# A change to a kernel

A Trainium2 kernel in raw Bass. Each change is traced through the code before it is run; then its result is given, and at the end why.

## The inputs

From the reference program:

~~~python
D_MODEL = 1024
BATCH = 1
SEQ = 256
DEPTH = 4
N_MIXERS = 3
HEAD_DIM = 64
RMS_EPS = 1e-6
NSA_HEADS = 16
NSA_GROUPS = 4
NSA_REP = NSA_HEADS // NSA_GROUPS
NSA_KV = NSA_GROUPS * HEAD_DIM
CMP_BLOCK = 32
CMP_STRIDE = 16
CMP_HIDDEN = 256
SLC_BLOCK = 64
SLC_TOPK = 16
WINDOW = 512
WIN_QBLOCK = 128
NSA_Q_CHUNK = 64
NSA_IN = NSA_HEADS * HEAD_DIM + 6 * NSA_KV + 3 * NSA_HEADS
NSA_SPLITS = [NSA_HEADS * HEAD_DIM + i * NSA_KV for i in range(7)]
MOBA_HEADS = 16
MOBA_BLOCK = 256
MOBA_TOPK = 3
MOBA_Q_CHUNK = 32
CONV_WIDTH = 3
D_FF = -(-8 * D_MODEL // (3 * 256)) * 256
DEPTH_2 = 2
MEM_LEN = 256
N_MIXERS_2 = 2
N_LAYERS_A = (DEPTH_2 + 1) // 2
N_LAYERS_B = DEPTH_2 // 2
MEM_HEADS = 4
MEM_HEAD_DIM = 128
MEM_W = MEM_HEADS * MEM_HEAD_DIM
CHUNK = 128
A_WIDTH = D_MODEL
A_GROUPS = 8
A_GROUP_DIM = A_WIDTH // A_GROUPS
MLA_HEADS = 8
Q_LORA = 512
KV_LORA = 256
NOPE_DIM = 128
ROPE_DIM = 64
V_DIM = 128
QK_DIM = NOPE_DIM + ROPE_DIM
ROPE_BASE = 10000.0
Q_BLOCK = 128
def setup_inputs(seed=0):
    out = dict(first_inputs(seed))
    for name, value in second_inputs(seed + 1).items():
        if name != "x":
            out[name + "_2"] = value
    return out
def setup_inputs(seed=0):
    import zlib
    import numpy as np
    out = dict(_drawn_inputs(seed))
    spreads = {}
    factors = {'mem_norm_g_2': 3.344,
     'mem_qn_g_2': 4.887,
     'mem_kn_g_2': 3.466,
     'a_ln_b_2': 2.711,
     'b_q_norm_g_2': 3.79,
     'b_qn_g_2': 3.256,
     'b_kn_g_2': 5.362,
     'moe_b_group_2': 3.065,
     'moe_b_expert_2': 3.12}
    for name, (base, spread) in spreads.items():
        noise = np.random.default_rng([zlib.crc32(name.encode()), seed]).standard_normal(out[name].shape)
        drawn = base * np.exp(spread * noise) if base else spread * noise
        out[name] = __import__('jax').numpy.asarray(drawn.astype(out[name].dtype))
    for name, factor in factors.items():
        out[name] = (out[name] * factor).astype(out[name].dtype)
    return out
~~~

## The kernel

This version passes the check below. Parts that the changes do not touch are left out, as marked.

~~~python
import math
from contextlib import ExitStack
import concourse.bass as bass
import numpy as np
from concourse import mybir
from concourse.alu_op_type import AluOpType as ALU
F32 = mybir.dt.float32
F32R = mybir.dt.float32r
BF16 = mybir.dt.bfloat16
I32 = mybir.dt.int32
ACT = mybir.ActivationFunctionType
AX = mybir.AxisListType.X
P = 128
T = 2
S = T * P
D = 1024
KD = D // P
PIECE = 2048
RING = 3
LOOKAHEAD = 2
FF = 256
# ... lines 22 to 29 left out
MEM_H, MEM_D = 4, 128
# ... lines 31 to 40 left out
class Tally:
    def __init__(self):
        self.piece = 0
        self.fill = 0
        self.at = 0
# ... lines 46 to 54 left out
        self.norm = 0
# ... lines 56 to 60 left out
        self.unit = 0
# ... lines 62 to 71 left out
    def splits(self, k):
        return self.split_base + k // 2 + (2 if self.single and k else 1)
# ... lines 74 to 78 left out
def build(nc, a, out):
    ctx = ExitStack()
    with ctx:
        def sb(name, shape, dt=F32):
            return ctx.enter_context(nc.sbuf_tensor(name, shape, dt))
        def sem(name):
            return ctx.enter_context(nc.semaphore(name))
        bank = [ctx.enter_context(nc.psum_tensor(f"bank{i}", [P, 512], F32)) for i in range(8)]
        raw = sb("raw", [P, RING, PIECE])
        head = sb("head", [P, RING, PIECE], F32R)
        tail = sb("tail", [P, RING, PIECE], F32R)
        h = sb("h", [P, T, D])
        at_z = -(-nc.sbuf_base // 32) * 32
        z = sb("z", [P, T, 3072])
        side = sb("side", [P, T, 2048])
        o = z[:, :, 0:1536]
        at_x = -(-nc.sbuf_base // 32) * 32
        xh = sb("xh", [P, 12, S], F32R)
        xl = sb("xl", [P, 12, S], F32R)
        at_qT = -(-nc.sbuf_base // 32) * 32
        qT = sb("qT", [P, 8, S])
        at_kT = -(-nc.sbuf_base // 32) * 32
        kT = sb("kT", [P, 16, S])
        q_odd = {"nsa": kT[:, 0:8, :], "moba": kT[:, 8:16, :]}
        def over_tile(name, shape, at, dt=F32R):
            return nc.alloc_sbuf_tensor_at(name, shape, dt, offset=at)
        slot_xh = over_tile("slot_xh", [P, 2, KD, P], at_z)
        slot_xl = over_tile("slot_xl", [P, 2, KD, P], at_z + 4 * 2 * D)
        pick = over_tile("pick", [P, T, SLOTS], at_qT)
        pickT = over_tile("pickT", [P, SLOTS // P, S], at_qT + 4 * T * SLOTS)
        row_h = over_tile("row_h", [P, T, KD, P], at_kT)
        row_l = over_tile("row_l", [P, T, KD, P], at_kT + 4 * T * D)
        more_probs = over_tile("more_probs", [P, 1024], at_x + 4 * 8 * S, F32)
        probT_slots = over_tile("probT_slots", [P, 1024], at_x + 4 * (12 + 8) * S, F32)
        strips_h = over_tile("strips_h", [P, 8, 2, STRIPS], at_kT)
        strips_l = over_tile("strips_l", [P, 8, 2, STRIPS], at_kT + 4 * 16 * STRIPS)
        rope_tmp = over_tile("rope_tmp", [P, 2 * S], at_x + 4 * 2 * S, F32)
        rope_odd = over_tile("rope_odd", [P, 4, S], at_x + 4 * 4 * S, F32)
        key_pairs = over_tile("key_pairs", [P, 2, NCMP + S], at_kT + 4 * 8 * S, F32)
        mqT = sb("mqT", [P, MEM_H, S])
        mkT = sb("mkT", [P, MEM_H, S])
        mv = sb("mv", [P, T, 512])
        prob = sb("prob", [P, 4, S])
        prob_slots = [prob[:, :, :].rearrange("p a b -> p (a b)"), more_probs[:, :]]
        sil = prob[:, 0:2, :]
        actb = prob[:, 2:4, :]
# ... lines 125 to 130 stand in the diff
        mem = z[:, :, D:2 * D]
        ident = sb("ident", [P, P])
        causal = sb("causal", [P, 3 * P], BF16)
        causal_up = sb("causal_up", [P, 3 * P], BF16)
# ... lines 135 to 162 left out
        rstd = sb("rstd", [P, 64])
# ... lines 164 to 243 left out
        split_tail = sem("split_tail")
        squares = sem("squares")
        variance = sem("variance")
        rstd_ready = sem("rstd_ready")
        head_var = sem("head_var")
        head_rstd = sem("head_rstd")
        h_ready = sem("h_ready")
        output_ready = sem("output_ready")
# ... lines 252 to 257 stand in the diff
        max_ready = sem("max_ready")
        prob_ready = sem("prob_ready")
        probT_ready = sem("probT_ready")
# ... lines 261 to 362 left out
        def over(ap, shape, *at):
            for k in at:
                ap = ap.unsqueeze(k)
            return ap.broadcast_to(shape)
# ... lines 367 to 382 left out
        def walk(e):
# ... lines 384 to 438 left out
            for i in range(2):
# ... lines 440 to 482 left out
                else:
                    e["prep"](lambda t, k: o_src(t, 8 + k), 4, None, "o", first=8)
                    e["gemm_out"](w_out, 12, begun=1)
# ... lines 486 to 491 stand in the diff
            return (0, 1) if n < WHOLE else (tile_of(n),)
        def jobs_before(n):
            return 2 * n if n < WHOLE else WHOLE + n
# ... lines 495 to 584 left out
        def flips_of_pairs(src, col, dst, n, first=0):
# ... lines 586 to 631 left out
        def plan_in(w, k0, K, chunks, dst, gelu=False, back=1, defer=False, between=None, pick=None, at={}):
# ... lines 633 to 664 left out
        def _(sp):
# ... lines 666 to 670 left out
            def gemm_in(w, k0, K, chunks, dst, gelu=False, back=1, defer=False, between=None, pick=None, at={}):
                kp = min(K, 4)
                m = kp // 2
                for c0, width in chunks:
                    for k in range(0, K, kp):
                        slot = raw_at(c.piece)[:, 0:kp * width].rearrange("p (k n) -> p k n", k=kp)
                        if pick:
                            slot = slot.rearrange("p k (n x) -> p k n x", x=P)
# ... lines 679 to 683 left out
                        else:
                            sp.dma_start(slot[:, 0:2], src[:, 0:2]).then_inc(first_loaded, 16)
                            load(0, [slot[:, 2], slot[:, 3]], [src[:, 2], src[:, 3]])
                        c.piece += 1
            def gemm_out(w, K, first=0, between=None, begun=None, tiles=None, at={}):
                for k in range(0, K, 2):
                    slot = raw_at(c.piece).rearrange("p (k n) -> p k n", k=2)
# ... lines 691 to 694 left out
            def glu(units, up, down, loaded=None, ahead=None, between=nothing):
                def gate_up_piece(u, k0, slot):
                    to = raw[:, slot, :].rearrange("p (k g n) -> p k g n", k=4, g=2)
                    for w in range(2):
                        sp.dma_start(to[:, :, w, :], up(u, w, k0).rearrange("(k p) n -> p k n", p=P))\
                            .then_inc(piece_loaded[slot], 16)
                def down_piece(u, slot):
                    to = raw[:, slot, :].rearrange("p (k n) -> p k n", k=2)
                    for j in range(2):
                        sp.dma_start(to[:, j, :], down(u, j)).then_inc(piece_loaded[slot], 16)
# ... lines 705 to 724 left out
            def nsa_compress(j):
# ... lines 726 to 731 left out
                for name in ("nsa_cmp_k_w1", "nsa_cmp_v_w1"):
                    w = a[name][j].rearrange("(j p) n -> p j n", p=P)
                    for b in range(2):
                        slot = raw_at(c.piece).rearrange("p (k n) -> p k n", k=8)
# ... lines 736 to 761 left out
            def load_memory():
# ... lines 763 to 766 left out
                for dst, src in ((final_gain, a["norm_final"].rearrange("(o n) -> o n", o=1)),
                                 (ln_gain, a["a_ln_g_2"]), (ln_bias, a["a_ln_b_2"])):
                    sp.dma_start(dst, src.broadcast_to([P, D])).then_inc(wide_loaded, 16)
            def moe(i):
                expert = {0: 0}
                def gate_up_piece(n, half):
                    to = raw_at(c.piece).rearrange("p (w k n) -> p w k n", w=2, k=4)
                    rows = "(k p) n -> p k n" if n < WHOLE else "(p k) n -> p k n"
                    if n == 1 and not half:
                        wait(sp, tail_made, raw_last[c.piece] + 1)
                        for hf, ready in enumerate((half_loaded, piece_loaded[raw_slot[c.piece]])):
                            for w, name in enumerate(("moe_w_gate_2", "moe_w_up_2")):
                                sp.dma_start(half_of(c.piece, hf)[:, w],
                                             a[name][i, expert[n]].rearrange(rows, k=KD)[:, 2 * hf:2 * hf + 2, :]).then_inc(ready, 16)
                        c.piece += 1
                        return
                    if n == 2 and not half:
                        sp.wait_ge(half_head, i + 1)
                    load(c.piece, [to[:, w, :, :] for w in range(2)],
                         [a[name][i, expert[n]].rearrange(rows, k=KD)[:, 4 * half:4 * half + 4, :]
                          for name in ("moe_w_gate_2", "moe_w_up_2")])
                    c.piece += 1
                def down_piece(n):
                    to = raw_at(c.piece).rearrange("p (j n) -> p j n", j=2)
                    load(c.piece, [to[:, j, :] for j in range(2)],
                         [a["moe_w_down_2"][i, expert[n], j * P:(j + 1) * P, :] for j in range(2)])
                    c.piece += 1
# ... lines 794 to 811 left out
            wait(sp, h_ready, c.h - 2)
            sp.dma_start(out_rows[:, :, 0:512], h[:, :, 0:512]).then_inc(stored, 16)
            for t in range(T):
                wait(sp, h_ready, c.h - 1 + t)
# ... lines 816 to 818 left out
        def _(pe):
            c = Tally()
            def setup():
                pe.wait_ge(consts_made, 1)
                pe.wait_ge(early_rows_loaded, 16 * 2)
                nc.tensor.transpose(bank[0][:, 0:EARLY], rows[0:EARLY, 0, :], ident[0:EARLY, 0:EARLY]).then_inc(gains_banked, 1)
            def late_setup():
                pe.wait_ge(rows_loaded, 16 * 13)
                nc.tensor.transpose(bank[7][:, 0:124], rows[0:124, 0, :], ident[0:124, 0:124])
                nc.tensor.transpose(bank[7][:, 128:216], rows[0:88, 1, :], ident[0:88, 0:88]).then_inc(gains_banked, 1)
# ... lines 829 to 842 left out
            def prep(src, K, gain, source, first=0, part=None):
# ... lines 844 to 860 left out
                for k0, n in parts(fills_of(K, gain, first), part):
                    if source == "x" and k0 == 4:
                        pe.wait_ge(x_rest_loaded, 16)
                    if source == "h":
                        pe.wait_ge(h_ready, c.h - (2 if k0 < 4 and c.halves else 0))
# ... lines 866 to 869 left out
            def three(y, x0, x1, cols, start, stop):
                nc.tensor.matmul(y, x0, cols(head), start=start, stop=False)
                nc.tensor.matmul(y, x0, cols(tail), start=False, stop=False)
                return nc.tensor.matmul(y, x1, cols(head), start=False, stop=stop)
            def chunk_bank_free():
                if c.sums:
                    pe.wait_ge(h_ready, c.sums[0])
# ... lines 877 to 881 left out
            def chunk_piece(k0, K, k, width, rows=range(4), at={}):
# ... lines 883 to 889 left out
                for kk in rows[0:kp]:
# ... lines 891 to 895 left out
                    if x % 2 == 0 or c.single and x == 1:
                        pe.wait_ge(split_tail, c.splits(x))
# ... lines 898 to 925 left out
            def out_half(k, t, last, splits, rows=range(2)):
                pe.wait_ge(split_tail, c.split_base + splits)
# ... lines 928 to 942 left out
            def gemm_out(w, K, first=0, between=None, begun=None, tiles=None, at={}):
# ... lines 944 to 947 left out
                elif tiles:
                    pe.wait_ge(split_tail, c.split_base + 2)
                for k in range(0 if begun is None else 4, K, 2):
                    pe.wait_ge(split_tail, c.split_base + k // 2 + 1)
                    pe.wait_ge(tail_made, c.piece + 1)
                    s = c.piece % RING
                    final = k == K - 2
# ... lines 955 to 961 left out
                    for i, (kk, t, hf) in enumerate(order):
# ... lines 963 to 966 left out
                        ins = three(bank[2 * t + hf][:, :], xh[:, x, t * P:(t + 1) * P],
                                    xl[:, x, t * P:(t + 1) * P],
                                    lambda r: r[:, s, kk * 1024 + hf * 512:kk * 1024 + hf * 512 + 512],
                                    k + kk == 0, k + kk == K - 1)
                        if final and kk == 1 and i < 7:
# ... lines 972 to 976 left out
                    if k // 2 in at:
                        at[k // 2]()
                c.h += 4
# ... lines 980 to 1002 stand in the diff
                        order = [(j, t, hf) for t, hf in sum_order(ahead) for j in range(2)]
                    for i, (j, t, hf) in enumerate(order):
                        x0, x1 = xh[:, k0 + j, t * P:(t + 1) * P], xl[:, k0 + j, t * P:(t + 1) * P]
                        y = bank[2 * t + hf][:, :]
                        at = j * 1024 + hf * 512
                        nc.tensor.matmul(y, x0, head[:, slot, at:at + 512], start=first and j == 0,
                                         stop=False, skip_group_check=True)
                        nc.tensor.matmul(y, x0, tail[:, slot, at:at + 512], start=False,
                                         stop=False, skip_group_check=True)
                        ins = nc.tensor.matmul(y, x1, head[:, slot, at:at + 512], start=False,
# ... lines 1013 to 1047 stand in the diff
                down_piece(c.piece % RING, False, True)
                c.piece += 1
                c.unit += units
                if ahead:
# ... lines 1052 to 1054 left out
            def flips(todo):
                for blocks, dst, m, scale in todo:
# ... lines 1057 to 1317 left out
            def moe(i):
                v0, c0 = c.unit, c.piece
                y0 = 8 * i
                def logits(k0):
                    pe.wait_ge(router_split, 1)
                    for k in range(k0, k0 + KD // 2):
                        pe.wait_ge(split_tail, c.splits(k))
# ... lines 1325 to 1391 left out
                def gate_up_piece(n, half, beside={}):
                    if n == 1 and not half:
                        pe.wait_ge(half_tail, i + 1)
                    else:
                        pe.wait_ge(tail_made, c.piece + 1)
                    r = c.piece % RING
                    for kk in range(4):
                        k = 4 * half + kk
                        if n == 1 and k == 2:
                            pe.wait_ge(tail_made, c.piece + 1)
                        if n in (WHOLE, last_of(1) + 1):
                            pe.wait_ge(slot_tails, 2 * KD * i + gathered(tile_of(n) // 2, k))
                        for s in tiles_of(n):
                            x0, x1 = [x[:, k, s * P:(s + 1) * P] for x in (xh, xl)] if n < WHOLE else slot_x(s, k)
                            ins = three(bank[gate_up_bank(n) + spot(n, s)][:, :].rearrange("p (w n) -> p w n", w=2),
                                        x0, x1,
                                        lambda x: x[:, r, :].rearrange("p (w k n) -> p k w n", w=2, k=4)[:, kk],
                                        k == 0, k == KD - 1)
                            if kk == 3 and s == tiles_of(n)[-1]:
                                ins.then_inc(piece_used, 1)
                            if (s, kk) in beside:
                                beside[s, kk]()
                    c.piece += 1
                def flip_of(t):
                    pe.wait_ge(gated, 2 * v0 + t + 1)
                    for j in range(2):
                        ins = nc.tensor.transpose(bank[6 - t][:, j * P:(j + 1) * P], actb[:, t, j * P:(j + 1) * P], ident[:, :])
                    ins.then_inc(gatedT, 1)
                def first_down(t, beside=None):
                    pe.wait_ge(gated_tail, 2 * v0 + t + 1)
# ... lines 1422 to 1453 left out
                def flip(n):
                    if n < WHOLE:
                        pe.wait_ge(gated, 2 * v0 + jobs_before(n + 1))
                        for j in range(2):
                            for t in range(T):
                                ins = nc.tensor.transpose(bank[6][:, j * S + t * P:j * S + (t + 1) * P],
                                                          actb[:, t, j * P:(j + 1) * P], ident[:, :])
                        ins.then_inc(gatedT, 2)
                    else:
                        b = spot(n, 0)
                        pe.wait_ge(gated, 2 * v0 + jobs_before(n) + 1)
                        for j in range(2):
                            ins = nc.tensor.transpose(bank[6 + b][:, j * P:(j + 1) * P], actb[:, b, j * P:(j + 1) * P],
                                                      ident[:, :])
                        ins.then_inc(gatedT, 1)
                def down_piece(n, beside=None):
                    pe.wait_ge(gated_tail, 2 * v0 + jobs_before(n + 1))
                    pe.wait_ge(tail_made, c.piece + 1)
                    if n == WHOLE:
                        pe.wait_ge(whole_added, T * i + 1)
                    elif n == last_of(0) + 1:
                        pe.wait_ge(pick_copied, i + 1)
                    elif n == last_of(1) + 1:
                        pe.wait_ge(y_tail, y0 + 2)
                    elif n == last_of(2) + 1:
                        pe.wait_ge(y_tail, y0 + 4)
                    firsts = (0,) + tuple(last_of(s) + 1 for s in range(-1, 3))
                    lasts = tuple(last_of(s) for s in range(-1, 4))
                    r = c.piece % RING
                    for j in range(2):
                        for s in tiles_of(n):
                            b = spot(n, s)
                            x0, x1 = ah[:, j, b * P:(b + 1) * P], al[:, j, b * P:(b + 1) * P]
                            for hf in range(2):
                                y = bank[2 * (s % 2) + hf][:, :]
                                at = j * D + hf * 512
                                nc.tensor.matmul(y, x0, head[:, r, at:at + 512], start=(n in firsts and j == 0),
                                                 stop=False, skip_group_check=True)
                                nc.tensor.matmul(y, x0, tail[:, r, at:at + 512], start=False, stop=False,
                                                 skip_group_check=True)
                                ins = nc.tensor.matmul(y, x1, head[:, r, at:at + 512], start=False,
                                                       stop=(n in lasts and j == 1), skip_group_check=True)
                        if j == 0 and beside:
                            beside()
                    ins.then_inc(piece_used, 1)
                    c.piece += 1
# ... lines 1500 to 1518 left out
                for n in range(1, N_EXPERT):
                    if n > 1:
                        pe.wait_ge(gated, 2 * v0 + jobs_before(n if n <= WHOLE else n - 1))
# ... lines 1522 to 1553 left out
        def _(act):
            c = Tally()
            def make_head(n, width):
                act.wait_ge(piece_loaded[raw_slot[n]], 32 * raw_turn[n])
                wait(act, piece_used, n - RING + 1)
                nc.scalar.activation(head[:, n % RING, 0:width], raw_at(n)[:, 0:width], ACT.Copy).then_inc(head_made, 1)
# ... lines 1560 to 1582 left out
            def setup():
# ... lines 1584 to 1587 left out
                nc.scalar.activation(gT[:, 0:EARLY], bank[0][:, 0:EARLY], ACT.Copy).then_inc(gains_ready, 1)
                act.wait_ge(gains_ready, 1)
            def late_setup():
                act.wait_ge(gains_banked, 2)
                nc.scalar.activation(gT[:, EARLY:124], bank[7][:, EARLY:124], ACT.Copy)
                nc.scalar.activation(rT[:, 0:88], bank[7][:, 128:216], ACT.Copy).then_inc(gains_ready, 1)
            def last_setup(n):
                act.wait_ge(small_loaded, 16 * 13)
                nc.scalar.activation(wrh, wr[:, :, :, :], ACT.Copy).then_inc(router_heads, 1)
                act.wait_ge(angles_ready, 1)
                nc.scalar.activation(sinb[:, :, :], ang[:, 0, :, :], ACT.Sin)
                nc.scalar.activation(cosb[:, :, :], ang[:, 0, :, :], ACT.Sin, scale=0.5).then_inc(sines_ready, 1)
            def prep(src, K, gain, source, first=0, part=None):
# ... lines 1601 to 1604 left out
                for k0, n in parts(fills_of(K, gain, first), part):
# ... lines 1606 to 1611 left out
                    else:
                        for i in range(n):
                            g = gain + k0 + i
                            ins = nc.scalar.activation(xh[:, x + i, :], b[:, i * S:(i + 1) * S], ACT.Copy,
                                                       scale=gT[:, g:g + 1])
# ... lines 1617 to 1620 left out
                    if source == "x" and k0 == 1:
                        act.wait_ge(first_loaded, 16)
                        nc.scalar.activation(head[:, 0, 0:1024], raw[:, 0, 0:1024], ACT.Copy).then_inc(first_head, 1)
                if source == "x":
                    act.wait_ge(piece_loaded[0], 32)
                    nc.scalar.activation(head[:, 0, 1024:2048], raw[:, 0, 1024:2048], ACT.Copy).then_inc(head_made, 1)
                    make_head(1, width_of[1])
            def stats(src, width):
                wait(act, h_ready, c.h)
# ... lines 1630 to 1634 left out
            def chunk_out(norm, chunk, dst, gelu):
                c0, width = chunk
                act.wait_ge(piece_used, c.piece)
                act.wait_ge(rstd_ready, norm + 1)
                pair = 2 * (c.chunk % 2)
                for t in range(T if gelu else 1):
                    r = T * norm + t
                    y = dst(t, c0, width)
                    nc.scalar.activation(y, as_dst(bank[pair + t][:, 0:width], y), ACT.Gelu if gelu else ACT.Copy, scale=rstd[:, r:r + 1]).then_inc(act_z_read, 1)
# ... lines 1644 to 1667 left out
            def gemm_out(w, K, first=0, between=None, begun=None, tiles=None, at={}):
                for k in range(0 if begun is None else 2, K, 2):
                    step()
                    if between and k == (0 if begun is None else 2):
                        between()
                    if k // 2 in at:
                        at[k // 2]()
                c.h += 4
            def final_norm():
                c.h += 2
# ... lines 1678 to 1693 stand in the diff
                    nc.scalar.activation(head[:, m % RING, :], raw[:, m % RING, :], ACT.Copy).then_inc(head_made, 1)
# ... lines 1695 to 1703 stand in the diff
                    head_of(u, m + 2)
                    gated_heads(u + (v0 - 1))
                    head_of(u, m + 3)
                    act.wait_ge(piece_used, 3 * u + (m + 2))
                    silu(u)
                    if more:
                        head_of(u, m + 4)
                with act.Fori(1, units - 1) as u:
                    unit(u, True)
                unit(units - 1, base + 3 * (units - 1) + 1 < len(width_of))
                c.piece = base + 3 * (units - 1)
# ... lines 1715 to 1732 left out
            def attend(part, jobs, beside={}):
                units = units_of(jobs)
                for i in range(len(units) + 3):
                    u = c.job + i - 2
                    if 2 <= i < len(units) + 2:
# ... lines 1738 to 1740 left out
                        nc.scalar.activation(probsT_of(u)[:, 0:w], bank[4 + u % 2][:, 0:w], ACT.Copy).then_inc(probT_copied, 1)
                    if i < len(units):
                        unit, u = units[i], c.job + i
                        wait(act, probT_ready, u - 3)
                        for t, ((lo, hi), (at, to)) in enumerate(zip(spans(unit), key_spans(unit))):
                            n = 2 * u + t
                            act.wait_ge(max_ready, 2 * u + 2)
                            if unit[t]["scale"]:
                                act.wait_ge(head_rstd, unit[t]["scale"][2])
                            nc.scalar.activation(probs(u)[:, lo:hi], score_bank(part, u)[:, at:to], ACT.Exp,
                                                 scale=scale_of(unit[t], t) if unit[t]["scale"] else -1.0,
# ... lines 1752 to 1773 left out
            def nsa_compress(j):
# ... lines 1775 to 1777 left out
                nc.scalar.activation(position_row, bank[7][HD:HD + 1, :], ACT.Copy).then_inc(position_copied, 1)
            def nsa_gelu(j):
# ... lines 1780 to 1784 left out
                nc.scalar.activation(hidden_w, hidden_w, ACT.Exp, scale=-2.0 * math.sqrt(2.0 / math.pi)).then_inc(hidden_exp, 1)
# ... lines 1786 to 1808 left out
            def nsa(j, w, chunk, dst):
                act.wait_ge(act_z_read, c.act_z)
                act.wait_ge(dve_z_read, c.dve_z)
                nc.scalar.activation(gate[:, :, :], z[:, :, 2560:2608], ACT.Exp, scale=-1.0).then_inc(gate_exp, 1)
# ... lines 1813 to 1929 left out
            def moe(i):
                v0, c0 = c.unit, c.piece
                n0 = T * (c.norm - 1)
                def slot_heads_of(g, k0):
                    act.wait_ge(slots_gathered, KD * i + KD // 2 * g + k0 // 2 + 1)
                    for k in (k0, k0 + 1):
                        nc.scalar.activation(slots_in(g, k, slot_xh, xh), gather_bank(g, k).rearrange("p (s n) -> p s n", s=2), ACT.Copy,
                                             scale=gN2[:, i, k:k + 1]).then_inc(slot_heads, 1)
# ... lines 1938 to 1940 left out
                def silu(n):
                    act.wait_ge(piece_used, c0 + gate_up_used(n))
                    for s in tiles_of(n):
                        b = spot(n, s)
                        r = rstd[:, n0 + s:n0 + s + 1] if n < WHOLE else cg[:, s, PER_TILE:PER_TILE + 1]
                        nc.scalar.activation(sil[:, b, :], bank[gate_up_bank(n) + b][:, 0:FF], ACT.Silu, scale=r)\
                            .then_inc(silu_done, 1)
                def first_silu(t):
                    if t:
                        act.wait_ge(piece_used, c0 + 2)
                    else:
                        act.wait_ge(first_tile, i + 1)
# ... lines 1953 to 1963 stand in the diff
                    else:
                        b = spot(n, 0)
                        nc.scalar.activation(ah[:, :, b * P:(b + 1) * P],
                                             bank[6 + b][:, 0:2 * P].rearrange("p (j s) -> p j s", j=2),
                                             ACT.Copy).then_inc(gated_head, 1)
                def y_heads(s):
                    last = last_of(s)
                    act.wait_ge(piece_used, c0 + 3 * last + 5 if last < N_EXPERT - 1 else c0 + 3 * N_EXPERT)
                    for hf in range(2):
                        nc.scalar.activation(rows_of(slot_xh, row_h, s)[:, hf * 512:(hf + 1) * 512],
                                             bank[2 * (s % 2) + hf][:, :], ACT.Copy).then_inc(y_head, 1)
                act.wait_ge(router_sums, i + 1)
                nc.scalar.activation(lgT[0:72, :], bank[0][0:72, 0:S], ACT.Copy).then_inc(router_copied, 1)
# ... lines 1977 to 1983 left out
                act.wait_ge(rstd_ready, c.norm)
# ... lines 1985 to 1990 left out
                nc.scalar.activation(half_in(head, c0 + 3, 0), half_of(c0 + 3, 0), ACT.Copy).then_inc(half_head, 1)
                act.wait_ge(piece_loaded[raw_slot[c0 + 3]], 32 * raw_turn[c0 + 3])
                nc.scalar.activation(half_in(head, c0 + 3, 1), half_of(c0 + 3, 1), ACT.Copy).then_inc(head_made, 1)
# ... lines 1994 to 1997 left out
                nc.scalar.activation(cwr[:, :, :, 0, :], cw[:, :, :, :], ACT.Copy).then_inc(weight_heads, 1)
# ... lines 1999 to 2039 left out
        def _(dve):
# ... lines 2041 to 2048 left out
            def make_tail(n, width):
                dve.wait_ge(head_made, n + 1)
                s = n % RING
                nc.vector.tensor_tensor(tail[:, s, 0:width], raw_at(n)[:, 0:width], head[:, s, 0:width].bitcast(F32),
                                        ALU.subtract).then_inc(tail_made, 1)
# ... lines 2054 to 2111 left out
            def prep(src, K, gain, source, first=0, part=None):
                if not first and (not part or part[0] == 0):
                    c.at = 0
                for k0, n in parts(fills_of(K, gain, first), part):
# ... lines 2116 to 2127 left out
                    ins.then_inc(split_tail, 1)
# ... lines 2129 to 2137 left out
                if source == "x":
                    dve.wait_ge(head_made, 1)
                    nc.vector.tensor_tensor(tail[:, 0, 1024:2048], raw[:, 0, 1024:2048], head[:, 0, 1024:2048].bitcast(F32),
                                            ALU.subtract).then_inc(tail_made, 1)
# ... lines 2142 to 2148 left out
            def chunk_out(norm, chunk, dst):
# ... lines 2150 to 2152 left out
                dve.wait_ge(rstd_ready, norm + 1)
                y = dst(1, c0, width)
                nc.vector.tensor_scalar(y, as_dst(bank[2 * (c.chunk % 2) + 1][:, 0:width], y), rstd[:, r:r + 1], None, ALU.mult).then_inc(dve_z_read, 1)
                c.chunk_read(False)
            def gemm_in(w, k0, K, chunks, dst, gelu=False, back=1, defer=False, between=None, pick=None, at={}):
                kp = min(K, 4)
                for c0, width in chunks:
# ... lines 2160 to 2167 left out
                        for x in at:
                            if (x > 4) == (k > 0):
                                at[x]()
                    if gelu:
# ... lines 2172 to 2178 stand in the diff
                for n, (t, hf) in enumerate(sum_order(ahead)):
                    if n < 3:
                        c.outputs += 1
                        dve.wait_ge(output_ready, c.outputs)
# ... lines 2183 to 2189 stand in the diff
                        ahead(2)
                    if ahead and n == 1:
                        ahead(3)
                        ahead(4)
                c.h += 4
            def early_tails(f, b):
                def run():
                    dve.wait_ge(split_head, c.split + 1)
                    nc.vector.tensor_tensor(xl[:, 2 * f:2 * f + 2, :], bank[b][:, :].rearrange("p (k s) -> p k s", k=2),
                                            xh[:, 2 * f:2 * f + 2, :].bitcast(F32), ALU.subtract).then_inc(split_tail, 1)
# ... lines 2200 to 2202 left out
            def gemm_out(w, K, first=0, between=None, begun=None, tiles=None, at={}):
                for k in range(0 if begun is None else 2, K, 2):
# ... lines 2205 to 2208 left out
                    if between and k == (0 if begun is None else 2):
                        between()
                    if k // 2 in at:
                        at[k // 2]()
                add_residual()
# ... lines 2214 to 2232 stand in the diff
                    nc.vector.tensor_tensor(tail[:, s, :], raw[:, s, :], head[:, s, :].bitcast(F32), ALU.subtract)\
                        .then_inc(tail_made, 1)
                step()
# ... lines 2236 to 2242 stand in the diff
                    tail_of(u, m + 2)
                    gated_tails(u + (v0 - 1))
                    tail_of(u, m + 3)
                    gate_unit(u)
                    if last:
                        gated_tails(u + v0, 10)
                    if not last or base + 3 * (units - 1) + 1 < len(width_of):
                        tail_of(u, m + 4)
                with dve.Fori(1, units - 1) as u:
                    unit(u, False)
                unit(units - 1, True)
# ... lines 2254 to 2260 stand in the diff
                for blocks, dst, m, scale in todo:
                    who, _ = c.flip_reader(act_fill_read, dve_fill_read)
                    if who == "dve":
                        dve.wait_ge(fill_ready, c.fill + 1)
                        b = bank[4 + c.at][0:m, :]
                        for y, k in copies_of(dst, scale):
# ... lines 2267 to 2270 left out
            def attend(part, jobs, beside={}):
                units = units_of(jobs)
                for i in range(len(units) + 3):
# ... lines 2274 to 2278 left out
                    if i < len(units):
# ... lines 2280 to 2283 left out
                            count(nc.vector.tensor_tensor(cs[:, :, unit[0]["head"], :], causal_cmp[:, :, :], score_bank(part, u)[:, 0:2 * w]
                                                          .rearrange("p (t x) -> p t x", t=T)[:, :, 0:NCMP], ALU.subtract))
# ... lines 2286 to 2296 left out
                        if unit[0]["scale"]:
                            link(ins)
                            dve.wait_ge(head_rstd, unit[0]["scale"][2])
                            both = negmax[:, 2 * u % 8:2 * u % 8 + 2]
                            nc.vector.scalar_tensor_tensor(both, both, -1.0, scale_pair(unit[0]), ALU.mult, ALU.mult).then_inc(max_ready, 2)
# ... lines 2302 to 2331 left out
            def scale_memory_keys():
                dve.wait_ge(head_rstd, c.heads)
                x = heads4(z[:, :, 1536:2048])
                nc.vector.tensor_tensor(x, x, over(memory_view(rsh), [P, T, MEM_H, MEM_D], 3), ALU.mult).then_inc(keys_normed, 1)
# ... lines 2336 to 2370 left out
            def nsa(j, w, chunk, dst):
# ... lines 2372 to 2396 left out
                def gated():
# ... lines 2398 to 2458 left out
            def conv(half):
# ... lines 2460 to 2465 left out
                for f in range(2 * half, 2 * half + 2):
# ... lines 2467 to 2469 left out
                    nc.vector.tensor_tensor(xl[:, x:x + 2, :], y, xh[:, x:x + 2, :].bitcast(F32),
                                            ALU.subtract).then_inc(split_tail, 1)
                    c.split += 1
            def final_norm():
                dve.wait_ge(rstd_ready, c.norm)
                dve.wait_ge(wide_loaded, 48)
                for t in range(T):
                    n = T * (c.norm - 1) + t
                    nc.vector.scalar_tensor_tensor(h[:, t, :], h[:, t, :], rstd[:, n:n + 1], final_gain,
                                                   ALU.mult, ALU.mult).then_inc(h_ready, 1)
# ... lines 2480 to 2593 left out
            def moe(i):
                v0, c0 = c.unit, c.piece
# ... lines 2596 to 2603 left out
                def row_tail(t):
                    dve.wait_ge(row_heads, T * i + t + 1)
                    nc.vector.tensor_tensor(row_l[:, t, :, :], h[:, t, :].rearrange("q (p k) -> q k p", k=KD),
                                            row_h[:, t, :, :].bitcast(F32), ALU.subtract).then_inc(row_tails, 1)
                def choose_group():
                    dve.wait_ge(rstd_ready, c.norm)
# ... lines 2610 to 2660 left out
                def rank_experts():
# ... lines 2662 to 2667 left out
                    nc.vector.tensor_copy(count_rows, unit_facts[:, 1:2].broadcast_to([32, P])).then_inc(counts_spread, 1)
# ... lines 2669 to 2876 left out
        def _(pool):
# ... lines 2878 to 2883 left out
            def setup():
# ... lines 2885 to 2928 left out
                tie, rank, base, turn = (unit_rows[:, q, :] for q in range(4))
# ... lines 2930 to 3046 left out
~~~

## The check

Each version is built for the chip and then run in the instruction-level simulator with its race detector on. The run must end, and the outputs must be finite and agree with the reference within bounds. A version can fail by a data race, a semaphore race, a deadlock, NaN or inf, wrong values, a read of memory that it has not written, or a refusal by the build. The simulator fills memory that was never written with NaN and refuses most reads of bytes that still belong to an earlier tile.

## Change 1, to the kernel above

~~~diff
--- before.py
+++ after.py
@@ -125,6 +125,8 @@
         ah = xh[:, 8:10, :]
         al = xl[:, 8:10, :]
         junk = qT[:, :, :].rearrange("p a b -> p (a b)").rearrange("p (t n) -> p t n", t=T)
+        both = over_tile("both", [P, 2, 12, S], at_x)
+        rstd_row, gate_low, up_low = mqT[:, 0, :], mqT[:, 1:3, :], mkT[:, 0:2, :]
         q_rope = over_tile("q_rope", [P, T, 512], at_x + 4 * (12 + 2) * S, F32)
         key_squares = kT[:, 8:16, :].rearrange("p a b -> p (a b)").rearrange("p (f t n) -> p f t n", f=2, t=T)
         memory_squares = rope_odd[:, :, :].rearrange("p a b -> p (a b)").rearrange("p (t n) -> p t n", t=T)
@@ -252,6 +254,12 @@
         silu_done = sem("silu_done")
         gated = sem("gated")
         gatedT = sem("gatedT")
+        rows_banked = sem("rows_banked")
+        rows_copied = sem("rows_copied")
+        low_copied = sem("low_copied")
+        gate_summed = sem("gate_summed")
+        gate_scaled = sem("gate_scaled")
+        acts_made = sem("acts_made")
         gated_head = sem("gated_head")
         gated_tail = sem("gated_tail")
         score_ready = sem("score_ready")
@@ -486,6 +494,8 @@
                 e["prep"](h_src, KD, G_N2 + 8 * i, "h")
                 e["stats"](lambda t: h[:, t, :], D)
                 e["moe"](i)
+        def low_bank(first, w, j):
+            return bank[first + 2 * w + j]
         def tile_of(n):
             return (n - WHOLE) // PER_TILE
         def tiles_of(n):
@@ -980,23 +990,30 @@
                 c.halves = True
             def glu(units, up, down, loaded=None, ahead=None, between=nothing):
                 v0 = c.unit
-                def gate_up_piece(k0, slot, first=4):
+                def gate_up_piece(k0, slot, first=4, beside=None):
                     for kk in range(4):
-                        if first == 2 and (kk % 2 == 0 or k0 + kk == 1):
-                            pe.wait_ge(split_tail, c.splits(k0 + kk))
-                        for t in range(T):
-                            ins = three(bank[first + t][:, :], xh[:, k0 + kk, t * P:(t + 1) * P],
-                                        xl[:, k0 + kk, t * P:(t + 1) * P],
-                                        lambda r: r[:, slot, kk * 512:(kk + 1) * 512], k0 + kk == 0, k0 + kk == KD - 1)
+                        k = k0 + kk
+                        if first == 0 and (kk % 2 == 0 or k == 1):
+                            pe.wait_ge(split_tail, c.splits(k))
+                        if beside and kk == 2:
+                            beside()
+                        for w in range(2):
+                            for j in range(2):
+                                at = kk * 512 + w * 256 + j * P
+                                y = low_bank(first, w, j)
+                                nc.tensor.matmul(y[:, :].rearrange("p (a s) -> p a s", a=2), head[:, slot, at:at + P], both[:, :, k, :],
+                                                 start=(k == 0), stop=False)
+                                ins = nc.tensor.matmul(y[:, 0:S], tail[:, slot, at:at + P], xh[:, k, :],
+                                                       start=False, stop=(k == KD - 1))
                     ins.then_inc(piece_used, 1)
-                def flip(v):
+                def spread_rows():
+                    pe.wait_ge(rstd_ready, c.norm)
+                    r = T * (c.norm - 1)
                     for t in range(T):
-                        pe.wait_ge(gated, 2 * v + (t + 1))
-                        for j in range(2):
-                            ins = nc.tensor.transpose(bank[6 + t][:, j * P:(j + 1) * P],
-                                                      actb[:, t, j * P:(j + 1) * P], ident[:, :])
-                        ins.then_inc(gatedT, 1)
-                def down_piece(slot, first, final, beside=None):
+                        ins = nc.tensor.matmul(bank[5][:, t * P:(t + 1) * P], rstd[:, r + t:r + t + 1].broadcast_to([P, P]), ident[:, :],
+                                               start=True, stop=True)
+                    ins.then_inc(rows_banked, 1)
+                def down_piece(slot, first, final):
                     k0 = 10 if final else 8
                     order = [(j, t, hf) for j in range(2) for t in range(T) for hf in range(2)]
                     if final:
@@ -1013,35 +1030,32 @@
                                                stop=final and j == 1, skip_group_check=True)
                         if final and j == 1 and i < 7:
                             ins.then_inc(output_ready, 1)
-                        if beside and i == 3:
-                            beside()
                         if final and ahead and i < 5:
                             ahead(i)
                     ins.then_inc(piece_used, 1)
                 for i in range(2):
                     pe.wait_ge(tail_made, c.piece + 1)
-                    gate_up_piece(4 * i, c.piece % RING, 2)
+                    gate_up_piece(4 * i, c.piece % RING, 0, spread_rows if i else None)
                     c.piece += 1
                 base = c.piece
-                def unit(u, first, beside=None):
+                layer = v0 // units
+                def unit(u, first):
                     n = 3 * u + (base - 3)
-                    if not first:
+                    if first:
+                        pe.wait_ge(rows_copied, layer + 1)
+                    else:
                         pe.wait_ge(gated, 2 * u + 2 * v0)
                     pe.wait_ge(tail_made, n + 1)
                     gate_up_piece(0, base % RING)
-                    flip(u + (v0 - 1))
                     pe.wait_ge(tail_made, n + 2)
                     gate_up_piece(4, (base + 1) % RING)
                     pe.wait_ge(gated_tail, 2 * u + 2 * v0)
                     pe.wait_ge(tail_made, n + 3)
-                    down_piece((base + 2) % RING, first, False, beside)
-                def flip_last():
-                    pe.wait_ge(gated, 2 * (v0 + units))
-                    flip(v0 + units - 1)
+                    down_piece((base + 2) % RING, first, False)
                 unit(1, True)
                 with pe.Fori(2, units - 1) as u:
                     unit(u, False)
-                unit(units - 1, False, flip_last)
+                unit(units - 1, False)
                 c.piece = base + 3 * (units - 1)
                 pe.wait_ge(gated_tail, 2 * (v0 + units))
                 pe.wait_ge(tail_made, c.piece + 1)
@@ -1678,16 +1692,16 @@
             def glu(units, up, down, loaded=None, ahead=None, between=nothing):
                 v0 = c.unit
                 r = T * (c.norm - 1)
+                layer = v0 // units
                 def silu(u, first=4):
-                    for t in range(T):
-                        nc.scalar.activation(sil[:, t, :], bank[first + t][:, 0:FF], ACT.Silu,
-                                             scale=rstd[:, r + t:r + t + 1]).then_inc(silu_done, 1)
+                    for w, low in enumerate((gate_low, up_low)):
+                        for j in range(2):
+                            nc.scalar.activation(low[:, j, :], low_bank(first, w, j)[:, S:2 * S], ACT.Copy).then_inc(low_copied, 1)
+                    act.wait_ge(gate_scaled, u + (v0 + 1))
+                    nc.scalar.activation(sil[:, :, :], sil[:, :, :], ACT.Silu).then_inc(silu_done, 2)
                 def gated_heads(v, k0=8):
-                    for t in range(T):
-                        act.wait_ge(gatedT, 2 * v + (t + 1))
-                        nc.scalar.activation(xh[:, k0:k0 + 2, t * P:(t + 1) * P],
-                                             bank[6 + t][:, 0:2 * P].rearrange("p (j s) -> p j s", j=2),
-                                             ACT.Copy).then_inc(gated_head, 1)
+                    act.wait_ge(acts_made, v + 1)
+                    nc.scalar.activation(xh[:, k0:k0 + 2, :], actb[:, :, :], ACT.Copy).then_inc(gated_head, 2)
                 def head_of(u, m):
                     act.wait_ge(piece_loaded[m % RING], 32 * u + 32 * (m // RING + 1))
                     act.wait_ge(piece_used, 3 * u + (m - RING + 1))
@@ -1695,9 +1709,10 @@
                 step()
                 step()
                 between(1)
-                act.wait_ge(rstd_ready, c.norm)
+                act.wait_ge(rows_banked, layer + 1)
+                nc.scalar.activation(rstd_row, bank[5][:, 0:S], ACT.Copy).then_inc(rows_copied, 1)
                 act.wait_ge(piece_used, c.piece)
-                silu(0, 2)
+                silu(0, 0)
                 base = c.piece
                 def unit(u, more):
                     m = base - 3
@@ -1953,11 +1968,11 @@
                     nc.scalar.activation(sil[:, t, :], bank[gate_up_bank(0) + t][:, 0:FF], ACT.Silu,
                                          scale=rstd[:, n0 + t:n0 + t + 1]).then_inc(silu_done, 1)
                 def first_heads(t):
-                    act.wait_ge(gatedT, 2 * v0 + t + 1)
+                    act.wait_ge(gatedT, 36 * i + t + 1)
                     nc.scalar.activation(ah[:, :, t * P:(t + 1) * P], bank[6 - t][:, 0:2 * P].rearrange("p (j s) -> p j s", j=2),
                                          ACT.Copy).then_inc(gated_head, 1)
                 def gated_heads(n):
-                    act.wait_ge(gatedT, 2 * v0 + jobs_before(n + 1))
+                    act.wait_ge(gatedT, 36 * i + jobs_before(n + 1))
                     if n < WHOLE:
                         nc.scalar.activation(ah[:, :, :], bank[6][:, :].rearrange("p (j s) -> p j s", j=2), ACT.Copy)\
                             .then_inc(gated_head, 2)
@@ -2172,7 +2187,7 @@
                         c.chunk_read(gelu)
                     else:
                         chunk_out(c.norm - back, (c0, width), dst)
-            def add_residual(ahead=None):
+            def add_residual(ahead=None, scale=None):
                 if ahead:
                     ahead(0)
                     ahead(1)
@@ -2183,7 +2198,11 @@
                     else:
                         dve.wait_ge(piece_used, c.piece)
                     x = h[:, t, hf * 512:(hf + 1) * 512]
-                    nc.vector.tensor_tensor(x, x, bank[2 * t + hf][:, :], ALU.add).then_inc(h_ready, 1)
+                    if scale is None:
+                        ins = nc.vector.tensor_tensor(x, x, bank[2 * t + hf][:, :], ALU.add)
+                    else:
+                        ins = nc.vector.scalar_tensor_tensor(x, bank[2 * t + hf][:, :], rstd[:, scale + t:scale + t + 1], x, ALU.mult, ALU.add)
+                    ins.then_inc(h_ready, 1)
                     if not ahead and n < 3:
                         quarter_step(n)
                     if ahead and n == 0:
@@ -2214,19 +2233,27 @@
             def glu(units, up, down, loaded=None, ahead=None, between=nothing):
                 v0 = c.unit
                 r = T * (c.norm - 1)
+                layer = v0 // units
                 def gate_unit(u, first=4):
-                    for t in range(T):
-                        k = rstd[:, r + t:r + t + 1]
-                        dve.wait_ge(silu_done, 2 * u + (2 * v0 + t + 1))
-                        nc.vector.scalar_tensor_tensor(actb[:, t, :], bank[first + t][:, FF:2 * FF], k, sil[:, t, :],
-                                                       ALU.mult, ALU.mult).then_inc(gated, 1)
+                    v = u + v0
+                    for j in range(2):
+                        dve.wait_ge(low_copied, 4 * u + (4 * v0 + j + 1))
+                        ins = nc.vector.tensor_tensor(sil[:, j, :], low_bank(first, 0, j)[:, 0:S], gate_low[:, j, :], ALU.add)
+                    ins.then_inc(gate_summed, 1)
+                    dve.wait_ge(rows_copied, layer + 1)
+                    dve.wait_ge(gate_summed, u + (v0 + 1))
+                    nc.vector.tensor_tensor(sil[:, :, :], sil[:, :, :], over(rstd_row, [P, 2, S], 1), ALU.mult).then_inc(gate_scaled, 1)
+                    for j in range(2):
+                        dve.wait_ge(low_copied, 4 * u + (4 * v0 + j + 3))
+                        ins = nc.vector.tensor_tensor(actb[:, j, :], low_bank(first, 1, j)[:, 0:S], up_low[:, j, :], ALU.add)
+                    ins.then_inc(gated, 2)
+                    dve.wait_ge(gated, 2 * u + (2 * v0 + 2))
+                    dve.wait_ge(silu_done, 2 * u + (2 * v0 + 2))
+                    nc.vector.tensor_tensor(actb[:, :, :], actb[:, :, :], sil[:, :, :], ALU.mult).then_inc(acts_made, 1)
                 def gated_tails(v, k0=8):
-                    for t in range(T):
-                        dve.wait_ge(gated_head, 2 * v + (t + 1))
-                        x = xh[:, k0:k0 + 2, t * P:(t + 1) * P].bitcast(F32)
-                        nc.vector.tensor_tensor(xl[:, k0:k0 + 2, t * P:(t + 1) * P],
-                                                bank[6 + t][:, 0:2 * P].rearrange("p (j s) -> p j s", j=2), x,
-                                                ALU.subtract).then_inc(gated_tail, 1)
+                    dve.wait_ge(gated_head, 2 * v + 2)
+                    nc.vector.tensor_tensor(xl[:, k0:k0 + 2, :], actb[:, :, :], xh[:, k0:k0 + 2, :].bitcast(F32),
+                                            ALU.subtract).then_inc(gated_tail, 2)
                 def tail_of(u, m):
                     dve.wait_ge(head_made, 3 * u + (m + 1))
                     s = m % RING
@@ -2236,7 +2263,7 @@
                 between(0)
                 step()
                 between(1)
-                gate_unit(0, 2)
+                gate_unit(0, 0)
                 base = c.piece
                 def unit(u, last):
                     m = base - 3
@@ -2254,7 +2281,7 @@
                 c.piece = base + 3 * (units - 1)
                 owe_step()
                 c.unit += units
-                add_residual(ahead)
+                add_residual(ahead, r)
                 if ahead:
                     deferred_step()
             def flips(todo):
~~~

### Trace

1. Hunks in order.
- Aliases: `both` over `xh`/`xl`; `rstd_row`, `gate_low`, `up_low` over `mqT`/`mkT`.
- Six new semaphores; `low_bank` maps (w, j) to bank `first + 2w + j`.
- PE `glu`: gate/up with weights stationary, banks 0..3 for unit 0 and 4..7 afterwards; `flip` removed; `spread_rows` in bank 5.
- ACT `glu`: low copies, one silu, heads taken from `actb`, `rows_copied`.
- ACT `moe`: base of the `gatedT` waits becomes `36 * i`.
- DVE: `add_residual` takes a scale; `gate_unit` and `gated_tails` are rewritten.

2. Alias layout. `xh` is 12·256·4 = 12288 bytes per partition, a multiple of 32, and `xl` is declared next. `probT_slots` at `at_x + 4 * (12 + 8) * S` relies on the same adjacency. So `both[:, 0, k]` is `xh[k]` and `both[:, 1, k]` is `xl[k]`, both float32r. The moving operand is 2·256 = 512 columns and the output is one bank of 512 fp32, the limit the Trainium skill's PSUM page gives.

3. Arithmetic of gate/up. The load views a slot as `(k g n)` with g=2, n=256, so `kk * 512 + w * 256 + j * P` picks 128 columns of gate or up. The output is [128 FF columns, 256 tokens]. Columns 0:256 hold head·xh, columns 256:512 head·xl, and the tail matmul adds tail·xh to 0:256. Adding the two halves gives the three-term product. `start=(k == 0)` clears the bank once; the second matmul has `start=False` and accumulates. Each (w, j) has its own bank, so no clear hits another group.
The `stop` falls only on columns 0:S. On the chip the PSUM page says `last_mm` has no effect. What the group check makes of a narrower stop is not shown, and these matmuls lack `skip_group_check`. It stays a residual risk.

4. Scaling. Formerly gate and up were both multiplied by rstd per token partition. Now tokens lie along the free axis. `spread_rows` computes the sum over k of rstd[k]·ident[k, n], which is rstd[n], in all 128 output rows. Gate is multiplied by it before Silu. Up is left unscaled, and `add_residual(ahead, r)` computes `bank * rstd + x`, with tokens again on partitions. Down is linear per token, so the result is unchanged. The `scalar_tensor_tensor` has one PSUM tensor, one SBUF tensor and an SBUF scalar, which is legal. `actb[:, j, :]` is FF block j by tokens, exactly what `xh[:, k0 + j, t * P:...]` expects; no transpose is needed.

5. Is `rstd` ready for PE? `pe.wait_ge(rstd_ready, c.norm)` precedes the read. Whether PE's own `c.norm` is advanced by its `stats` lies in left-out lines. If it stayed 0 the slice would start at -2; nothing printed shows that it does. Can the wait hang? It sits at kk=2 of the second piece. The first piece has already signalled, and ACT's second `step()` needs only that from PE. No printed producer of rstd needs the second piece.

6. Bank 5 at `spread_rows`. The prep fills use `bank[4 + c.at]`. Before `beside()` at k=6, PE waits `c.splits(6)`, which covers the earlier fills, bank 5's among them. Two start/stop matmuls write columns 0:128 and 128:256; the second clears bits, not data. ACT copies after `rows_banked`; unit 1 writes bank 5 only after `rows_copied >= layer + 1`. D_FF is 2816, so units = 11 and v0 is 0, 11, 22, 33 for the four layers: layer 0..3.

7. Banks 0 and 1 for unit 0 are new there. They last held output sums; prep with source "h" waits `h_ready` at `c.h` for k0 ≥ 4, so all four residual reads are done before `glu` starts. The first down piece starts banks 0..3 again after `gated_tail >= 2 + 2 * v0`. That increment follows `gated_head`, `acts_made`, and therefore every read of unit 0.

8. Banks 4..7 for a middle unit, u=5, v0=0. PE waits `gated >= 10`. That count comes from unit 4's second up sum, which follows its gate sums on DVE and waited `low_copied >= 4*4+4 = 20`, so ACT's four copies are done. Could ACT and DVE read one bank together? DVE reads gate bank j after count 4u+j+1 and up bank j after 4u+j+3. ACT copies in order (gate 0, gate 1, up 0, up 1), so each bank is handed over first.

9. SBUF hazards on DVE. The gate sum is followed by a wait on `gate_summed` before the in-place multiply; the up sum by `gated`. The product also waits `silu_done >= 2u + 2v0 + 2`, met by the single increment of 2. These supply the completion waits that the VectorE page demands for same-engine read-after-write. `gated_tails` reads `actb` after `gated_head`, which ACT raised after `acts_made`. Next unit's `actb` write follows that `gated_head` wait too.

10. Low buffers and `rstd_row`. ACT rewrites `gate_low` in unit u after `gated_heads` of u-1, whose `acts_made` wait follows all DVE reads. `rstd_row` of the next layer is rewritten after the last unit's `gate_scaled`. Is `mqT`/`mkT` live during a glu? Both are sized by MEM_H, the memory mixer of the second model, and memory is loaded into `z`, which the first model uses. The flips that fill them are left out; no printed line has them live here.

11. Overwriting `xh[8:10]` for v=u-1. Unit u-1's down piece must be finished. ACT calls `head_of(u, m + 2)` first, waiting `piece_used >= 3u + base - 3`, exactly that piece. The last unit's DVE tail uses chunks 10 and 11. PE's `both` reads touch only k<8, so the bytes are disjoint.

12. Cycle test, u=1. PE first piece needs `rows_copied` and tails already made; ACT then passes `head_of(m + 3)`. PE second piece ends, ACT makes four copies, DVE raises `gate_scaled` without needing `silu_done`, ACT silus, DVE raises `acts_made`. PE's down piece wants, besides `tail_made`, only unit 0's `gated_tail`. No cycle. At u=10 the same order holds; then PE waits `gated_tail` 22.

13. `gatedT` now counts only in `moe`. A moe gives WHOLE + N_EXPERT increments. N_EXPERT = WHOLE + 4·PER_TILE; values 32, 4, 7 give 8 + 28 = 36, though the constants are left out. `gated`, `silu_done`, `gated_head` and `gated_tail` still rise 2 per glu unit, so moe's `2 * v0` bases remain right.

14. Weighing. No fault follows from a printed line. The riskiest new access is reuse of banks 4..7, closed by `pe.wait_ge(gated, 2 * u + 2 * v0)` behind the `low_copied` waits. Unseen: PE's `c.norm`, the group check, moe's constants. The forecast is a pass.

Verdict before the run: it passes the check (chance of passing: 77 in 100).

### Result

The version read memory that it had not written, or went out of bounds.

~~~text
RuntimeError: Attempt to read data for sbuf tensor both_62 (id: 33) accessed memory that's potentially conflicting with
  - xh (line 83, 
~~~

## Trying a fix

The message, which is cut after line 83, refuses a read made through `both_62` because the bytes belong to `xh`. `both = over_tile("both", [P, 2, 12, S], at_x)` is a second tensor at the address of `xh` and `xl`. Its only printed reader is the gate/up matmul with `both[:, :, k, :]`, while the printed activations in `prep` write those bytes as `xh` and the subtractions write the rest as `xl`. Nothing ever writes through `both`. Step 2 has the addresses right, 12288 bytes apart, but an equal address does not pass ownership. A repair has to make writer and reader one tensor: allocate `both` once and let `xh` and `xl` be its slices. That keeps the 512-column matmul, which splitting the read would lose. `rstd_row`, `gate_low` and `up_low` are already slices of their tensors.

~~~diff
--- before.py
+++ after.py
@@ -94,6 +94,6 @@
         o = z[:, :, 0:1536]
         at_x = -(-nc.sbuf_base // 32) * 32
-        xh = sb("xh", [P, 12, S], F32R)
-        xl = sb("xl", [P, 12, S], F32R)
+        both = sb("both", [P, 2, 12, S], F32R)
+        xh, xl = both[:, 0, :, :], both[:, 1, :, :]
         at_qT = -(-nc.sbuf_base // 32) * 32
         qT = sb("qT", [P, 8, S])
@@ -126,5 +126,4 @@
         al = xl[:, 8:10, :]
         junk = qT[:, :, :].rearrange("p a b -> p (a b)").rearrange("p (t n) -> p t n", t=T)
-        both = over_tile("both", [P, 2, 12, S], at_x)
         rstd_row, gate_low, up_low = mqT[:, 0, :], mqT[:, 1:3, :], mkT[:, 0:2, :]
         q_rope = over_tile("q_rope", [P, T, 512], at_x + 4 * (12 + 2) * S, F32)
~~~

Writes through `xh` and `xl` and the wide read now name one tensor with the same 24576 bytes at `at_x`, so the refusal should go and the other overlays keep their offsets. The new risk is a left-out line that needs `xh` as a tensor rather than a slice; printed uses only index it. The first read stopped the run, so later faults may be hidden: the narrow `stop`, the liveness of `mqT` and `mkT`, or a bank race. Chance of passing: 72 in 100.

The patched version passed the check.

The run confirms the shared-tensor repair; the patched version was not run on a chip. Addresses, instructions and waits stay as they were, so the patch quiets the check while the program does the same as before. It gives up no overlap and no part of the change. "printed uses only index it" is false: `slots_in(g, k, slot_xh, xh)` hands over the whole slice. The pass also clears the forecast's listed risks in this check.

## Why change 1 failed

The stated check decides the case: it "refuses most reads of bytes that still belong to an earlier tile", whatever the addresses and semaphores say. Before the change PE read these operands under the names that had written them.

On a chip the operand would reach the same bytes. The Trainium skill's SBUF page takes an operand as a start address with steps and counts, so only the checker objects (not run on a chip).

The trace in hindsight. Step 2 went wrong. It held that "`both[:, 0, k]` is `xh[k]` and `both[:, 1, k]` is `xl[k]`", which is true of addresses, and let that settle the alias. It never asked under which name the bytes are written, though the check's text names that refusal.

Step 11 used `both` only to compare byte ranges, and step 14 ranked bank reuse as the riskiest access, missing this one. Its sentence "No fault follows from a printed line" is false: the `over_tile` line, the matmul that reads `both` and the stated check together give the refusal.

Step 13's "32, 4, 7" were not printed; they fit 36 but prove nothing. The patched version keeps `36 * i`. Step 3's doubt about a narrower `stop` is no fault in this check: the patched version keeps those matmuls.

To carry over. When a change adds an overlay tensor by address, find a write through that same tensor, covering the bytes to be read, before its first read; if the data was written under the older names, this simulator refuses most such reads even where the bytes coincide, whereas a slice view of one allocation is accepted.
